# A change to a kernel

A Trainium2 kernel in raw Bass. Each change is traced through the code before it is run; then its result is given, and at the end why.

## The inputs

From the reference program:

~~~python
D_MODEL = 2048
BATCH = 1
SEQ = 128
DEPTH = 1
DEC_BATCH = 1
DEC_SEQ = 256
PAST_LEN = 128
GRID_W = 64
N_HEADS = 16
N_KV_HEADS = 4
HEAD_DIM = D_MODEL // N_HEADS
Q_WIDTH = N_HEADS * HEAD_DIM
KV_WIDTH = N_KV_HEADS * HEAD_DIM
HY_WIDTH = D_MODEL // 2
HY_SHORT_K = 3
HY_EMB_DIM = 33
HY_FILTER_HIDDEN = 64
HY_FAST_DECAY = 0.3
HY_SLOW_DECAY = 1.5
HY_DECAY_TARGET = 1e-2
N_BRANCH = 2
IN_WIDTH = Q_WIDTH + 2 * KV_WIDTH + 3 * HY_WIDTH + N_BRANCH * D_MODEL
N_EXPERTS = 16
EXPERT_FF = D_MODEL // 2
CAPACITY_FACTOR = 2
Q_BLOCK = 128
ROPE_THETA = 10000.0
NORM_EPS = 1e-6
kernel_name = 'hybrid_diffusion_attn_hyena_ec_step'
~~~

The reference program's inputs, by name, type and shape:

~~~text
x_prompt: float32 [1, 128, 2048]
x_sample: float32 [1, 256, 2048]
cache_k_ctx: float32 [1, 1, 128, 4, 128]
cache_v_ctx: float32 [1, 1, 128, 4, 128]
c: float32 [1, 2048]
c_ctx: float32 [2048]
w_ada: float32 [1, 2048, 12288]
b_ada: float32 [1, 12288]
g_pre_mix: float32 [1, 2048]
g_post_mix: float32 [1, 2048]
g_pre_ffn: float32 [1, 2048]
g_post_ffn: float32 [1, 2048]
w_in: float32 [1, 2048, 10240]
q_norm_g: float32 [1, 128]
k_norm_g: float32 [1, 128]
w_attn_o: float32 [1, 2048, 2048]
hy_conv_w: float32 [1, 3, 3072]
hy_conv_b: float32 [1, 3072]
hy_f1_w: float32 [1, 33, 64]
hy_f1_b: float32 [1, 64]
hy_sin_freq: float32 [1, 64]
hy_f2_w: float32 [1, 64, 64]
hy_f2_b: float32 [1, 64]
hy_f3_w: float32 [1, 64, 2048]
hy_skip: float32 [1, 1024]
w_hy_o: float32 [1, 1024, 2048]
w_out: float32 [1, 2048, 2048]
w_router: float32 [1, 2048, 16]
w_exp_gate: float32 [1, 16, 2048, 1024]
w_exp_up: float32 [1, 16, 2048, 1024]
w_exp_down: float32 [1, 16, 1024, 2048]
~~~

## The kernel

This version passes the check below. Parts that the changes do not touch are left out, as marked.

~~~python
from contextlib import ExitStack
import math
import numpy as np
import concourse.bass as bass
from concourse import mybir
F32 = mybir.dt.float32
ALU = mybir.AluOpType
ACT = mybir.ActivationFunctionType
AX_X = mybir.AxisListType.X
ds = bass.ds
P = 128
D = 2048
KT = D // P
NC_ = 512
HK = 8
TC, TL = 128, 256
T = TC + TL
TH = T // 2
MT = T // P
SEG = ((0, TC), (TC, T))
NH, NKV, HD = 16, 4, 128
GRP = NH // NKV
KVW = NKV * HD
# ... lines 24 to 29 stand in the diff
CAPC, CAPL = 2 * TC // NE, 2 * TL // NE
# ... lines 31 to 46 left out
C_COND, C_BADA, C_GPRE1, C_GPOST1, C_GPRE2, C_GPOST2, C_CW, C_CB, C_SKIP = 0, 32, 128, 144, 160, 176, 192, 264, 288
N_COLS = 296
# ... lines 49 to 52 left out
def build(nc, x_prompt, x_sample, cache_k, cache_v, cols, w_ada, w_in, qk_g, w_attn_o, f1_w, f_vec, f2_w,
# ... lines 54 to 56 left out
    with ctx:
        def sb(name, n):
            return ctx.enter_context(nc.sbuf_tensor(name, [P, n], F32))
        def sem(name):
            return ctx.enter_context(nc.semaphore(name))
        def view(t, off, *dims):
            n = int(np.prod(dims))
            v = t[:, off:off + n]
            if len(dims) == 1:
                return v
            names = "abcd"[:len(dims)]
            return v.rearrange(f"p ({' '.join(names)}) -> p {' '.join(names)}",
                               **{k: d for k, d in zip(names[1:], dims[1:])})
        ring_t = sb("ring", 4 * HK * NC_)
        RA, RB, RC = sb("RA", MT * D), sb("RB", MT * D), sb("RC", MT * D)
        RE, RF, RG = sb("RE", 2 * MT * D), sb("RF", 3072), sb("RG", 2048)
        KC = sb("KC", N_COLS + N_TABS)
        MODS = sb("MODS", 192 + 64 + 64)
        SM = sb("SM", 184)
        XX = sb("XX", 3840)
        ring = view(ring_t, 0, 4, HK, NC_)
        wide = view(ring_t, 0, 4, KT, 2 * P)
# ... lines 79 to 82 left out
        col = KC[:, 0:N_COLS]
# ... lines 84 to 95 left out
        hT = view(RB, 0, KT, T)
# ... lines 97 to 104 left out
        mixT = view(RC, 0, KT, T)
# ... lines 106 to 112 left out
        fv = view(RE, 11776, 3)
# ... lines 114 to 120 stand in the diff
        qN = [view(t, off, 4, MT, HD) for t, off in q_at]
# ... lines 122 to 132 left out
        t_a, t_b = view(RF, 1536, NC_), view(RF, 2048, NC_)
# ... lines 134 to 139 stand in the diff
        early_w, late_w = [view(RC, 4096 + j * 512, HYH, P) for j in range(4)], \
# ... lines 141 to 153 left out
        acc_c = [view(RG, 0, NC_), view(RG, NC_, NC_)]
        acc_b = [view(RG, 3 * NC_, NC_), view(RF, 2048, NC_)]
# ... lines 156 to 177 left out
        smx = view(SM, 20, MT)
# ... lines 179 to 185 stand in the diff
        MODS_AT = 384
        def bank(b, n=512, off=0, p0=0, p1=P):
            return PS[p0:p1, b, off:off + n]
        landed = [sem(f"landed{j}") for j in range(4)]
        blocks_used = sem("blocks_used")
        hy_tile, qkv_tile, wo_tile = (sem(n) for n in ("hy_tile", "qkv_tile", "wo_tile"))
        unit, unit_read, unit_added, unit_weights, mixed = (
            sem(n) for n in ("unit", "unit_read", "unit_added", "unit_weights", "mixed"))
        piece_in = [sem(f"piece_in{j}") for j in range(12)]
        piece_used, gu_done, down_done = sem("piece_used"), sem("gu_done"), sem("down_done")
# ... lines 196 to 203 stand in the diff
        sumsq1, xn1, xn1_a = (sem(n) for n in ("sumsq1", "xn1", "xn1_a"))
        means, roots = sem("means"), sem("roots")
        tr1, tr1_v, tr1_a, f_rev0 = sem("tr1"), sem("tr1_v"), sem("tr1_a"), sem("f_rev0")
        f_mm, f_arg, f_sin, f_taps, f_tapmm = (sem(n) for n in ("f_mm", "f_arg", "f_sin", "f_taps", "f_tapmm"))
        f_sumdiff, f_dft, f_spec_a, f_spec_v = (sem(n) for n in ("f_sumdiff", "f_dft", "f_spec_a", "f_spec_v"))
        mod1_read, conv_free, conv_mid = sem("mod1_read"), sem("conv_free"), sem("conv_mid")
        u_ready, u_tr, u_cp, u_dft, z_ready, z_inv, yh_done = (
            sem(n) for n in ("u_ready", "u_tr", "u_cp", "u_dft", "z_ready", "z_inv", "yh_done"))
        qkv_raw, qk_done = sem("qkv_raw"), sem("qk_done")
# ... lines 213 to 218 left out
        sig_ready, forms = sem("sig_ready"), sem("forms")
        one_ready, ada_used, acc_ready = sem("one_ready"), sem("ada_used"), sem("acc_ready")
# ... lines 221 to 230 left out
        facc_zero, xe_st, sc_st, e_silu, e_h, e_htr, e_hT, e_yc, e_sc, e_acc = (
            sem(n) for n in ("facc_zero", "xe_st", "sc_st", "e_silu", "e_h", "e_htr", "e_hT", "e_yc", "e_sc",
                             "e_acc"))
# ... lines 234 to 260 stand in the diff
            if p_:
# ... lines 262 to 268 left out
        def unit_at(which, p, j):
            return HEAD_UNITS.index((which, p, j)) + 1
        def sum_at(which, p, c):
            return HEAD_SUMS.index((which, p, c)) + 1
        def by_unit(n):
            return N_GH <= n < N_GA and not from_ada(n)
        def last_unit(n):
# ... lines 276 to 286 stand in the diff
        def home_of(e, q):
# ... lines 288 to 302 left out
        def block(w, h, c):
            return w[h * HK * P:(h + 1) * HK * P, ds(c * NC_, NC_)].rearrange("(k p) n -> p k n", p=P)
        def columns_of(w, c, s):
            return w[:, c * NC_ + s * 2 * P:c * NC_ + (s + 1) * 2 * P].rearrange("(k p) n -> p k n", p=P)
        blk = ctx.enter_context(nc.Block())
        @blk.sync
        def _(sp):
# ... lines 310 to 334 left out
            sp.dma_start(first_b, rows_of_first(6, 8)).then_inc(first_in, 16)
            turn(2, [(w_ada, 0, 2), (w_ada, 1, 2), (w_ada, 0, 6), (w_ada, 1, 6)])
# ... lines 337 to 369 stand in the diff
                else:
                    sp.wait_ge(blocks_used, by_pe(n - 4))
            def half_block(n, w, h, c):
                slot_free(n)
                sp.dma_start(ring[:, n % 4], block(w, h, c)).then_inc(landed[n % 4], 16)
# ... lines 375 to 386 stand in the diff
                half_block(N_GH + 5 * c + 3, w_hy_o, 0, c)
# ... lines 388 to 484 left out
        def _(pe):
            mm, trp = nc.tensor.matmul, nc.tensor.transpose
# ... lines 487 to 507 left out
            def ada_sums(b, acc=acc_c, to=None):
                pe.wait_ge(acc_ready, b - 7)
                for j in range(4):
# ... lines 511 to 532 stand in the diff
                        w = first_a[:, k, :]
# ... lines 534 to 541 left out
            def tokens(n, b0, lhs, free, free_at, done, then):
# ... lines 543 to 655 left out
            for c in range(4):
                last = first_channels(c, HK + 4, KT)
# ... lines 658 to 671 stand in the diff
                last.then_inc(u_tr, 1)
# ... lines 673 to 705 left out
                last.then_inc(at_trq, 1)
# ... lines 707 to 721 stand in the diff
                elif p == 5:
# ... lines 723 to 726 left out
                    u_tokens(1, 1, 5)
# ... lines 728 to 733 stand in the diff
                elif p == 9:
# ... lines 735 to 737 left out
                    inverse(0)
                elif p < 13:
                    inverse(p - 9)
                elif p < 16:
                    pe.wait_ge(z_ready, p - 10)
                    u_spectrum(1, p - 13)
                elif p == 16:
                    pe.wait_ge(z_ready, 6)
# ... lines 746 to 751 stand in the diff
                    pe.wait_ge(yh_done, 8)
# ... lines 753 to 756 left out
                    keys(2, 5)
# ... lines 758 to 771 stand in the diff
                pe.wait_ge(at_qT, h + 1)
# ... lines 773 to 785 left out
            def attend(h):
# ... lines 787 to 792 left out
                for kt in range(3):
# ... lines 794 to 806 stand in the diff
                elif p > 0:
                    pe.wait_ge(unit_read, unit_at(which, p - 1, 6 - j))
            def weights_of(p):
                return early_w if p < 3 else late_w
            def gate_units(p, j0, j1):
                n, w = gate_at(p), weights_of(p)
                for j in range(j0, j1):
                    bank_read("gate", p, j)
                    b = H0[j % 2]
                    if j == 0:
                        block_in(n)
                        last = product(b, quarter(n, 0, 0), lambda k: hT[:, k, 0:TH], True)
# ... lines 819 to 837 stand in the diff
# ... lines 838 to 840 left out
                for j in range(j0, j1):
                    bank_read("proj", p, j)
                    b = H1[j % 2]
                    if j == 0:
                        block_in(n)
                        last = product(b, part(0, 0), lambda k: hyT[:, k, 0:TH], True, HYH)
# ... lines 847 to 853 stand in the diff
                    elif j == 4:
                        last = product(b, part(0, 1), lambda k: hyT[:, k, TH:T], False, HYH)
# ... lines 856 to 862 stand in the diff
# ... lines 863 to 915 left out
            def proj_pair(p):
# ... lines 917 to 923 left out
                product(b0, quarter(n, 0, 0), lambda k: head(k)[:, 0:TH], True).then_inc(p_unit, 1)
# ... lines 925 to 931 stand in the diff
                pe.wait_ge(p_added, 3 * p + 1)
                product(b1, lambda k: p_w1[:, k, :], lambda k: o_s1[:, k, :], True).then_inc(p_unit, 1)
# ... lines 934 to 1219 left out
        def _(act):
# ... lines 1221 to 1271 left out
            def middle_tap(i):
                for j in range(4):
                    if j < 3:
                        act.wait_ge(hy_tile, i * 3 + (j + 1))
                    else:
                        act.wait_ge(blocks_used, i * 2 + (4 * B_HY + 2))
# ... lines 1278 to 1287 stand in the diff
                A(uN[:, m, half * NC_:(half + 1) * NC_], bank(b), ACT.Copy).then_inc(u_cp, 1)
# ... lines 1289 to 1344 left out
                act.nop().then_inc(at_exp, 1)
# ... lines 1346 to 1368 stand in the diff
                A(mixT[:, 2 * p + 1, :], mixT[:, 2 * p + 1, :], ACT.Tanh, scale=0.5).then_inc(sig_ready, 1)
# ... lines 1370 to 1535 left out
        def _(pool):
# ... lines 1537 to 1553 left out
            def head_roots(i):
# ... lines 1555 to 1571 stand in the diff
                add_units("gate", p, 11)
# ... lines 1573 to 1631 left out
        def _(dve):
# ... lines 1633 to 1705 left out
            def ada_half(h, tiles, acc, k0=0, k1=HK):
                for k in range(k0, k1):
                    kk, w = h * HK + k, tiles(k)
                    for c in range(2):
                        if kk == 0:
                            last = ts_(acc[c], w, cond[:, kk, c:c + 1], None, ALU.mult)
                        else:
                            last = stt(out=acc[c], in0=w, scalar=cond[:, kk, c:c + 1], in1=acc[c],
                                       op0=ALU.mult, op1=ALU.add)
                    if k == HK - 1:
                        last.then_inc(ada_used, 1)
                    dve.drain()
# ... lines 1718 to 1721 left out
            filter_spectrum(11)
# ... lines 1723 to 1730 stand in the diff
                    w = col[:, ds(i * 4 + (C_CW + 48 * tap + j), 1)]
                    for lo, hi in SEG:
                        a, b = (lo + 1, hi) if tap == 0 else (lo, hi - 1)
                        o = -1 if tap == 0 else 1
                        last = stt(out=hyT[:, ds(i * 4 + j, 1), a:b].rearrange("p o t -> p (o t)"),
                                   in0=bank(j, b - a, a + o), scalar=w,
                                   in1=hyT[:, ds(i * 4 + j, 1), a:b].rearrange("p o t -> p (o t)"),
                                   op0=ALU.mult, op1=ALU.add)
                    if tap == 0:
                        dve.drain()
                last.then_inc(conv_free, 1)
            def outer_taps(i):
                for j in range(4):
                    outer_tap(i, j)
            def gated_input(half):
                a, b = HYT + 4 * half, 2 * HYT + 4 * half
                dve.drain()
                tt(hyT[:, b:b + 4, :], hyT[:, b:b + 4, :], hyT[:, a:a + 4, :], ALU.mult).then_inc(u_ready, 1)
            def ada_fold(acc):
# ... lines 1750 to 1790 stand in the diff
# ... lines 1791 to 1805 left out
            def hyena_out(n):
                dve.wait_ge(z_inv, n + 1)
                dve.drain()
                stt(out=tmp[:, 0:T], in0=hyT[:, 2 * HYT + n, :], scalar=col[:, C_SKIP + n:C_SKIP + n + 1],
                    in1=bank(5, T), op0=ALU.mult, op1=ALU.add)
                dve.drain()
                tt(hyT[:, n, :], tmp[:, 0:T], hyT[:, n, :], ALU.mult).then_inc(yh_done, 1)
# ... lines 1813 to 1856 left out
            def qk_norm(i, raw):
                qk_squares(i, raw)
# ... lines 1859 to 1893 stand in the diff
                V.reduce_max(mx[:, p, 0:1], bank(B_S[0], 384), AX_X)
# ... lines 1895 to 1918 left out
            def ada_beside_heads(k0, k1):
                for k in range(k0, k1):
# ... lines 1921 to 1927 left out
                    if k % 16 == 15:
                        ada_fold(acc_c)
# ... lines 1930 to 1936 stand in the diff
                if p > 0:
                    dve.wait_ge(unit, unit_at("proj", p - 1, 3))
                b = wide[:, n % 4]
                for h in range(2):
                    ks = slice(h * HYH, (h + 1) * HYH)
                    tt(w[h], b[:, ks, P:2 * P], b[:, ks, 0:P], ALU.subtract)
                dve.drain()
                for h in range(2):
                    ks = slice(HK + h * HYH, HK + (h + 1) * HYH)
                    last = tt(w[2 + h], b[:, ks, P:2 * P], w[h], ALU.subtract)
                last.then_inc(unit_weights, 1)
# ... lines 1948 to 1979 left out
            def head_forms(form):
# ... lines 1981 to 1991 left out
                if form == 4:
# ... lines 1993 to 1999 stand in the diff
                tt(b[:, 0:HK, P:2 * P], b[:, HK:KT, P:2 * P], b[:, 0:HK, P:2 * P], ALU.subtract)
                tt(w2, b[:, HK:KT, P:2 * P], w1, ALU.subtract).then_inc(unit_weights, 1)
# ... lines 2002 to 2017 left out
            def merge_attn(p, j):
# ... lines 2019 to 2026 left out
                tt(mixT[:, 2 * p + j, :], mixT[:, 2 * p + j, :], sig_a[j], ALU.add).then_inc(mixed, 1)
            def ada_steps(p, k0, k1):
# ... lines 2029 to 2045 stand in the diff
# ... lines 2046 to 2366 left out
        lo, hi = math.log(1e-2) / 1.5, math.log(1e-2) / 0.3
# ... lines 2368 to 2423 left out
~~~

## The check

Each version is built for the chip and then run in the instruction-level simulator with its race detector on. The run must end, and the outputs must be finite and agree with the reference within bounds. A version can fail by a data race, a semaphore race, a deadlock, NaN or inf, wrong values, a read of memory that it has not written, or a refusal by the build. The simulator fills memory that was never written with NaN and refuses most reads of bytes that still belong to an earlier tile.

## Change 1, to the kernel above

~~~diff
--- before.py
+++ after.py
@@ -24,6 +24,7 @@
 HYW = D // 2
 HYT = HYW // P
 HYH = HYT // 2
+PAIRS = range(2, 12)
 PAST = 128
 NE = 16
 FF = D // 2
@@ -114,7 +115,6 @@
         hyT = view(RE, 0, 3 * HYT, T)
         first_a, first_b = view(RC, 0, 6, NC_), view(RF, 0, 2, NC_)
         first_c = view(RE, 9216, 4, NC_)
-        ada8 = [view(RE, 5120, HK, NC_), view(RE, 1536, 6, NC_), view(RF, 1024, 2, NC_)]
         uN = view(RE, 9216, MT, HYW)
         kN, vN = view(RE, 3072, MT, KVW), view(RE, 4608, MT, KVW)
         q_at = ((RF, 0), (RE, 6144), (RE, 7680), (RE, 9216))
@@ -134,6 +134,10 @@
         gain_b = view(RF, 2560, 2, HD)
         sig_a, y_a = [view(RA, 5760, T), view(RE, 11776, T)], [view(XX, 3072, T), view(XX, 3456, T)]
         h_s1, h_s2, h_s4 = view(XX, 0, HK, TH), view(XX, 1536, HK, TH), view(RA, 4224, HK, TH)
+        f_s3, f_s4 = view(RC, 0, HK, TH), view(RC, 1536, HK, TH)
+        f_w1, f_w2 = view(RF, 0, HK, P), view(RF, 1024, HK, P)
+        y_f = [view(XX, 3072, 2, T), view(RE, 11264, 2, T)]
+        spare_f = [view(RE, 9216 + j * TH, TH) for j in range(3)]
         u_s1, u_s2, u_s4 = view(XX, 3072, HYH, TH), view(RE, 3072, HYH, TH), view(RE, 3840, HYH, TH)
         y_h = [view(RG, 1024, T), view(RE, 11776, T)]
         spare = [view(RE, 10752, TH), view(RE, 10944, TH), view(RA, 5760, TH)]
@@ -179,7 +183,7 @@
         m8 = view(SM, 12, 8)
         rstd_r, ss_r = view(SM, 48, MT), view(SM, 51, MT)
         PS = ctx.enter_context(nc.psum_tensor("PS", [P, 8, 512], F32))
-        H0, H1, B_Q0, B_Q, B_S, B_P, B_O = (3, 5), (4, 2), 5, 6, (0, 1), (0, 1), 6
+        HY_B, H0, H1, B_Q0, B_Q, B_S, B_P, B_O = ((4, 5), (2, 3)), (3, 5), (4, 2), 5, 6, (0, 1), (0, 1), 6
         B_T, B_TR1 = (0, 1, 6, 7), (4, 5, 7)
         B_DOWN = ((2, 3), (0, 1), (2, 3), (0, 1))
         A0, A1 = (3, 5), (4, 0)
@@ -196,8 +200,7 @@
         small_in, x_in, filt_in, f3_in, dec_in, dft_in, inv_in, qk_in, cache_in, xres_in, wr_in = (
             sem(n) for n in ("small_in", "x_in", "filt_in", "f3_in", "dec_in", "dft_in", "inv_in", "qk_in",
                              "cache_in", "xres_in", "wr_in"))
-        first_in, third_in, ada8_in, ada8_hi, hT_ready = (
-            sem(n) for n in ("first_in", "third_in", "ada8_in", "ada8_hi", "hT_ready"))
+        first_in, third_in, hT_ready = (sem(n) for n in ("first_in", "third_in", "hT_ready"))
         xs_in = [sem("xs_in0"), sem("xs_in1")]
         out_done = sem("out_done")
         cond_ready, rows_copied, cols_done = sem("cond_ready"), sem("rows_copied"), sem("cols_done")
@@ -234,27 +237,33 @@
         y_half = sem("y_half")
         sumsq4, diag2_ready, g2_bc, g2_used, y_ready = (
             sem(n) for n in ("sumsq4", "diag2_ready", "g2_bc", "g2_used", "y_ready"))
-        IN_GA = 5 * KT // 2
+        IN_HEADS = 3 * len(PAIRS)
+        IN_GA = IN_HEADS + 5 * KT // 2
         MEAN_QK, MEAN_OUT, MEAN_ROUTER, MEAN_Y = 1, 6, 9, 10
         B_HY = ADA_A // 2
         N_QKV = 4 * (B_HY + 6)
-        N_GH = N_QKV + 16
+        N_GH = N_QKV + 24
         N_GA = N_GH + 20
         N_WO = N_GA + 24
         N_EX = N_WO + 8
         def from_ada(n):
-            if n < 4 * B_HY or n >= N_WO:
-                return False
+            if N_QKV <= n < N_GH:
+                return n % 4 >= 2
             if N_GH <= n < N_GA:
                 return (n - N_GH) % 5 in (1, 4)
             if N_GA <= n < N_WO:
                 return (n - N_GA) % 3 == 2
-            return n % 4 >= 2 and not N_QKV <= n < N_QKV + 8
+            return False
+        def no_load(n):
+            return N_QKV + 16 <= n < N_GH and n % 4 >= 2
+        def arrived(n):
+            return 16 * (n // 4) + (0, 16, -16, -16)[n % 4] - (32 if n % 4 >= 2 and n >= N_GH else 0)
         def gate_at(p):
             return N_GH + 5 * (p // 2) + p % 2 * 2
         def hyo_at(p):
             return N_GH + 5 * (p // 2) + 3
-        HEAD_UNITS, HEAD_SUMS = [], []
+        HEAD_UNITS = [("hyena", s_, j) for s_ in PAIRS for j in range(7)]
+        HEAD_SUMS = [("hyena", s_, c_) for s_ in PAIRS for c_ in (11, 22, 12)]
         for p_ in range(KT // 2):
             HEAD_UNITS += [("gate", p_, j) for j in range(4 if p_ else 5)]
             HEAD_SUMS += [("gate", p_, 11)]
@@ -276,11 +285,11 @@
             c, r = (n - N_GH) // 5, (n - N_GH) % 5
             return unit_at("proj", 2 * c + 1, 6) if r == 3 else unit_at("gate", 2 * c + r // 2, 6)
         def by_pe(n):
-            return sum(not from_ada(i) and not by_unit(i) for i in range(n + 1))
+            return 4 * B_HY + 2 + sum(not from_ada(i) and not by_unit(i) for i in range(N_QKV, n + 1))
         def by_dve(n):
-            return sum(from_ada(i) for i in range(n + 1))
+            return 8 + sum(from_ada(i) and not no_load(i) for i in range(N_QKV, n + 1))
         def qkv_at(i):
-            return N_QKV + 2 * i + 2 * max(0, i - 4)
+            return N_QKV + 4 * i
         QKV_ORDER = (4, 5, 0, 1, 2, 3)
         RING, SUMS, ROWS, SELS, OUTS = [0, 1, 2, 3, 4, 5, 6, 7], [8, 9, 10], [11, 12, 13], [14, 15], [16]
         HOMES = RING + SUMS + ROWS + SELS + OUTS + RING + SUMS + ROWS + SELS + RING + ROWS + RING + ROWS + RING + ROWS[:1] + RING
@@ -337,33 +346,46 @@
             sp.wait_ge(f_tapmm, 4 * MT)
             sp.dma_start(first_c, rows_of_first(8, 12)).then_inc(third_in, 16)
             turn(3, [(w_ada, 0, 3), (w_ada, 1, 3), (w_ada, 0, 7), (w_ada, 1, 7)])
-            def rows_of_ada8(k0, k1):
-                return w_ada[k0 * P:k1 * P, 8 * NC_:9 * NC_].rearrange("(k p) n -> p k n", p=P)
-            sp.wait_ge(f_dft, 12)
-            sp.dma_start(ada8[0], rows_of_ada8(0, 8)).then_inc(ada8_in, 16)
             sp.wait_ge(blocks_used, 4 * B_HY - 2)
             sp.dma_start(ring[:, 1, 0:4, :], rows_of_first(12, 16)).then_inc(landed[1], 16)
-            sp.dma_start(ada8[1], rows_of_ada8(8, 14)).then_inc(ada8_hi, 16)
-            sp.dma_start(ada8[2], rows_of_ada8(14, 16)).then_inc(ada8_hi, 16)
-            sp.wait_ge(blocks_used, 4 * B_HY - 3)
-            sp.dma_start(ring[:, 0], block(w_in, 0, 7)).then_inc(landed[0], 16)
-            for h in range(2):
-                sp.wait_ge(blocks_used, 4 * B_HY - 1 + h)
-                sp.dma_start(ring[:, 2 + h], block(w_ada, h, 9)).then_inc(landed[2 + h], 16)
-            sp.wait_ge(blocks_used, 2 + 4 * B_HY)
-            sp.dma_start(ring[:, 1], block(w_in, 1, 7)).then_inc(landed[1], 16)
-            def hyena_turn(i):
-                sp.wait_ge(blocks_used, i * 2 + (4 * B_HY - 1))
-                sp.dma_start(ring[:, 0], block(w_in, 0, i + 6)).then_inc(landed[0], 16)
-                for h in range(2):
-                    sp.wait_ge(ada_used, i * 2 + (h - 1))
-                    sp.dma_start(ring[:, 2 + h], block(w_ada, h, i + 8)).then_inc(landed[2 + h], 16)
-                sp.wait_ge(blocks_used, i * 2 + 4 * B_HY)
-                sp.dma_start(ring[:, 1], block(w_in, 1, i + 6)).then_inc(landed[1], 16)
-            with sp.Fori(2, 6) as i:
-                hyena_turn(i)
+            def hyena_pair(s):
+                if s == 2:
+                    sp.wait_ge(blocks_used, 4 * B_HY - 3)
+                elif s == 3:
+                    sp.wait_ge(blocks_used, 4 * B_HY + 2)
+                else:
+                    sp.wait_ge(unit, unit_at("hyena", s - 2, 6))
+                sp.dma_start(wide[:, s % 2], columns_of(w_in, 6 + s // 2, s % 2)).then_inc(landed[s % 2], 16)
+            def hyena_ada(b, h):
+                if b == 8:
+                    sp.wait_ge(blocks_used, 4 * B_HY - 1 + h)
+                else:
+                    sp.wait_ge(ada_used, 2 * (b - 9) + h + 1)
+                sp.dma_start(ring[:, 2 + h], block(w_ada, h, b)).then_inc(landed[2 + h], 16)
+            hyena_pair(2)
+            hyena_ada(8, 0)
+            hyena_ada(8, 1)
+            hyena_pair(3)
+            hyena_ada(9, 0)
+            hyena_pair(4)
+            hyena_ada(9, 1)
+            hyena_pair(5)
+            hyena_pair(6)
+            hyena_ada(10, 0)
+            hyena_pair(7)
+            hyena_ada(10, 1)
+            hyena_pair(8)
+            hyena_pair(9)
+            hyena_ada(11, 0)
+            hyena_pair(10)
+            hyena_ada(11, 1)
+            hyena_pair(11)
             def slot_free(n):
-                if from_ada(n - 4):
+                if N_QKV <= n < N_QKV + 2:
+                    sp.wait_ge(unit, unit_at("hyena", 10 + n - N_QKV, 6))
+                elif n < N_QKV + 4:
+                    sp.wait_ge(ada_used, 7 + n - (N_QKV + 2))
+                elif from_ada(n - 4):
                     sp.wait_ge(ada_used, by_dve(n - 4))
                 elif by_unit(n - 4):
                     sp.wait_ge(unit, last_unit(n - 4))
@@ -375,12 +397,30 @@
             def two_tiles(n, w, c, s):
                 slot_free(n)
                 sp.dma_start(wide[:, n % 4], columns_of(w, c, s)).then_inc(landed[n % 4], 16)
-            for i in range(6):
-                for h in range(2):
-                    half_block(qkv_at(i) + h, w_in, h, QKV_ORDER[i])
-                if i >= 4:
-                    for h in range(2):
-                        half_block(qkv_at(i) + 2 + h, w_ada, h, 10 + i)
+            def of_qkv(i, h):
+                half_block(qkv_at(i) + h, w_in, h, QKV_ORDER[i])
+            def of_ada(b, h):
+                half_block(qkv_at(b - 12) + 2 + h, w_ada, h, b)
+            of_qkv(0, 0)
+            of_ada(12, 0)
+            of_qkv(0, 1)
+            of_ada(12, 1)
+            of_qkv(1, 0)
+            of_ada(13, 0)
+            of_qkv(1, 1)
+            of_ada(13, 1)
+            of_qkv(2, 0)
+            of_qkv(2, 1)
+            of_ada(14, 0)
+            of_qkv(3, 0)
+            of_ada(14, 1)
+            of_qkv(3, 1)
+            of_qkv(4, 0)
+            of_ada(15, 0)
+            of_qkv(4, 1)
+            of_ada(15, 1)
+            of_qkv(5, 0)
+            of_qkv(5, 1)
             for c in range(4):
                 two_tiles(N_GH + 5 * c, w_in, 16 + c, 0)
                 half_block(N_GH + 5 * c + 1, w_ada, 0, 16 + c)
@@ -511,22 +551,7 @@
                     last = mm(bank(7, 2, to + 2 * j) if to else PS[:, 6, ds(b * 8 + 2 * j, 2)], acc[0][:, paired(j)], halves, start=True, stop=True)
                 last.then_inc(cols_done, 1)
             def block_in(n):
-                pe.wait_ge(landed[n % 4], 16 * (n // 4) + (16 if n % 4 == 1 else 0))
-            def channels(i, sums=None):
-                for h in range(2):
-                    pe.wait_ge(landed[h], (i + B_HY) * 16 + 16 * h)
-                    for c in range(4):
-                        if h == 0:
-                            pe.wait_ge(conv_free, i * 4 + (c + 1))
-                        for k in range(HK):
-                            last = mm(bank(c, T), ring[:, h, k, c * P:(c + 1) * P],
-                                      hT[:, h * HK + k, :], start=(h == 0 and k == 0),
-                                      stop=(h == 1 and k == HK - 1))
-                        if h == 1 and c < 3:
-                            last.then_inc(hy_tile, 1)
-                        if sums is not None and h == 0 and c == 1:
-                            ada_sums(sums)
-                    last.then_inc(blocks_used, 1)
+                pe.wait_ge(landed[n % 4], arrived(n))
             def first_channels(c, k0, k1):
                 for k in range(k0, k1):
                     if k < 6:
@@ -658,14 +683,51 @@
                 if c < 3:
                     last.then_inc(hy_tile, 1)
             last.then_inc(blocks_used, 2)
+            def quarter(n, h, c):
+                return lambda k: wide[:, n % 4, h * HK + k, c * P:(c + 1) * P]
+            def product(b, w, x, start, kn=HK):
+                for k in range(kn):
+                    last = mm(bank(b, TH), w(k), x(k), start=start and k == 0, stop=k == kn - 1,
+                              skip_group_check=not start)
+                return last
+            def hyena_units(s):
+                n = s % 2
+                for j in range(7):
+                    if j >= 2:
+                        pe.wait_ge(unit_read, unit_at("hyena", s, j - 2))
+                    elif s >= 4:
+                        pe.wait_ge(unit_read, unit_at("hyena", s - 2, 6 - j))
+                    elif s == 3:
+                        pe.wait_ge(conv_free, 4)
+                    b = HY_B[s % 2][j % 2]
+                    if j == 0:
+                        pe.wait_ge(landed[n], 16 * (B_HY + s // 2 + n))
+                        last = product(b, quarter(n, 0, 0), lambda k: hT[:, k, 0:TH], True)
+                    elif j == 1:
+                        last = product(b, quarter(n, 1, 0), lambda k: hT[:, HK + k, 0:TH], True)
+                    elif j == 2:
+                        pe.wait_ge(forms, 1)
+                        pe.wait_ge(unit_weights, 3 * (s - 2) + 1)
+                        last = product(b, lambda k: f_w2[:, k, :], lambda k: h_s2[:, k, :], False)
+                    elif j == 3:
+                        last = product(b, lambda k: f_w1[:, k, :], lambda k: h_s1[:, k, :], True)
+                    elif j == 4:
+                        pe.wait_ge(unit_weights, 3 * (s - 2) + 2)
+                        last = product(b, quarter(n, 0, 1), lambda k: f_s3[:, k, :], False)
+                    elif j == 5:
+                        last = product(b, quarter(n, 1, 1), lambda k: f_s4[:, k, :], False)
+                    else:
+                        pe.wait_ge(unit_weights, 3 * (s - 2) + 3)
+                        last = product(b, quarter(n, 1, 0), lambda k: hT[:, HK + k, TH:T], False)
+                    last.then_inc(unit, 1)
             pe.wait_ge(one_ready, 2)
-            channels(1)
-            ada_sums(8, acc_b)
-            channels(2, sums=9)
+            for s in PAIRS:
+                hyena_units(s)
+                if s == 5:
+                    ada_sums(8)
+                elif s == 8:
+                    ada_sums(9, acc_b)
             ada_sums(10)
-            with pe.Fori(3, 6) as i:
-                channels(i)
-                ada_sums(i + 8)
             def u_tokens(half, m, b):
                 for c in range(4):
                     last = trp(bank(b, P, c * P), hyT[:, 2 * HYT + half * 4 + c, m * P:(m + 1) * P], ident)
@@ -707,15 +769,17 @@
             def beside_qkv(p):
                 if p == 0:
                     pe.wait_ge(u_ready, 1)
+                    pe.wait_ge(unit_read, unit_at("hyena", 10, 6))
                     u_tokens(0, 0, 4)
                 elif p == 1:
                     u_tokens(0, 1, 5)
                 elif p == 2:
-                    pe.wait_ge(conv_free, 28)
+                    pe.wait_ge(unit_read, unit_at("hyena", 11, 6))
                     u_tokens(0, 2, 3)
                 elif p == 3:
                     pe.wait_ge(u_cp, 3)
                     u_spectrum(0, 0)
+                    ada_sums(11, acc_b)
                 elif p == 4:
                     pe.wait_ge(u_ready, 2)
                     u_tokens(1, 0, 5)
@@ -728,6 +792,7 @@
                 elif p == 7:
                     pe.wait_ge(z_ready, 2)
                     u_spectrum(0, 2)
+                    ada_sums(12)
                 elif p == 8:
                     pe.wait_ge(u_cp, 5)
                     u_tokens(1, 2, 5)
@@ -746,6 +811,8 @@
                     inverse(4)
                 elif p < 20:
                     inverse(p - 12)
+                    if p == 17:
+                        ada_sums(13)
                 elif p == 24:
                     pe.wait_ge(qk_done, 1)
                     pe.wait_ge(cache_in, 32)
@@ -758,14 +825,14 @@
                 elif p == 28:
                     pe.wait_ge(at_kT, 2)
                     keys(3, 3)
-                elif p == 32:
+                elif p == 26 + 1:
                     ada_sums(14)
                 elif p == 34:
                     pe.wait_ge(at_kT, 4)
                     queries(0)
             for i in range(6):
-                tokens(qkv_at(i), 0, hT, conv_free if i == 0 else qkv_raw,
-                       (lambda m: 25 + m) if i == 0 else (lambda m: 3 * (i - 1) + m + 1),
+                tokens(qkv_at(i), 0, hT, unit_read if i == 0 else qkv_raw,
+                       (lambda m: unit_at("hyena", 11 if m == 2 else 10, 6)) if i == 0 else (lambda m: 3 * (i - 1) + m + 1),
                        qkv_tile, lambda h, m: beside_qkv(6 * i + 3 * h + m))
             def scores(h):
                 g = h // GRP
@@ -794,13 +861,6 @@
                     last = mm(bank(B_O, TL, TC), vcN[:, g] if kt == 2 else vN[:, 1 + kt, g],
                               probT[:, kt * 256:(kt + 1) * 256], start=kt == 0, stop=kt == 2)
                 last.then_inc(at_o, 1)
-            def quarter(n, h, c):
-                return lambda k: wide[:, n % 4, h * HK + k, c * P:(c + 1) * P]
-            def product(b, w, x, start, kn=HK):
-                for k in range(kn):
-                    last = mm(bank(b, TH), w(k), x(k), start=start and k == 0, stop=k == kn - 1,
-                              skip_group_check=not start)
-                return last
             def bank_read(which, p, j):
                 if j >= 2:
                     pe.wait_ge(unit_read, unit_at(which, p, j - 2))
@@ -819,19 +879,19 @@
                     elif j == 1:
                         last = product(b, quarter(n, 1, 0), lambda k: hT[:, HK + k, 0:TH], True)
                     elif j == 2:
-                        pe.wait_ge(forms, 1)
-                        pe.wait_ge(unit_weights, 5 * p + 1)
+                        pe.wait_ge(forms, 2)
+                        pe.wait_ge(unit_weights, IN_HEADS + 5 * p + 1)
                         last = product(b, lambda k: w[2 + k // HYH][:, k % HYH, :], lambda k: h_s2[:, k, :], False)
                     elif j == 3:
                         last = product(b, lambda k: w[k // HYH][:, k % HYH, :], lambda k: h_s1[:, k, :], True)
                     elif j == 4:
-                        pe.wait_ge(forms, 2)
-                        pe.wait_ge(unit_weights, 5 * p + 2)
+                        pe.wait_ge(forms, 3)
+                        pe.wait_ge(unit_weights, IN_HEADS + 5 * p + 2)
                         last = product(b, quarter(n, 0, 1), lambda k: hT[:, k, TH:T], False)
                     elif j == 5:
                         last = product(b, quarter(n, 1, 1), lambda k: h_s4[:, k, :], False)
                     else:
-                        pe.wait_ge(unit_weights, 5 * p + 3)
+                        pe.wait_ge(unit_weights, IN_HEADS + 5 * p + 3)
                         last = product(b, quarter(n, 1, 0), lambda k: hT[:, HK + k, TH:T], False)
                     last.then_inc(unit, 1)
             def proj_units(p, j0, j1):
@@ -847,7 +907,7 @@
                     elif j == 1:
                         last = product(b, part(1, 0), lambda k: hyT[:, HYH + k, 0:TH], True, HYH)
                     elif j == 2:
-                        pe.wait_ge(unit_weights, 5 * p + 4)
+                        pe.wait_ge(unit_weights, IN_HEADS + 5 * p + 4)
                         last = product(b, lambda k: w[1][:, k, :], lambda k: u_s2[:, k, :], False, HYH)
                     elif j == 3:
                         last = product(b, lambda k: w[0][:, k, :], lambda k: u_s1[:, k, :], True, HYH)
@@ -856,7 +916,7 @@
                     elif j == 5:
                         last = product(b, part(1, 1), lambda k: u_s4[:, k, :], False, HYH)
                     else:
-                        pe.wait_ge(unit_weights, 5 * p + 5)
+                        pe.wait_ge(unit_weights, IN_HEADS + 5 * p + 5)
                         last = product(b, part(1, 0), lambda k: hyT[:, HYH + k, TH:T], False, HYH)
                     last.then_inc(unit, 1)
             pe.wait_ge(qkv_raw, 18)
@@ -925,7 +985,7 @@
                 if p > 0:
                     pe.wait_ge(p_added, 3 * p)
                 product(b1, quarter(n, 1, 0), lambda k: head(HK + k)[:, 0:TH], True).then_inc(p_unit, 1)
-                pe.wait_ge(forms, 3)
+                pe.wait_ge(forms, 4)
                 pe.wait_ge(unit_weights, IN_GA + 4 * p + 3)
                 pe.wait_ge(p_copied, 4 * p + 1)
                 product(b0, lambda k: p_w2[:, k, :], lambda k: o_s2[:, k, :], False).then_inc(p_unit, 1)
@@ -1278,10 +1338,40 @@
                     A(hyT[:, ds(i * 4 + j, 1), :], bank(j, T), ACT.Identity,
                       bias=col[:, ds(i * 4 + (C_CB + j), 1)],
                       scale=col[:, ds(i * 4 + (C_CW + 24 + j), 1)]).then_inc(conv_mid, 1)
+            def read_units(which, p, j0, j1):
+                if which == "hyena":
+                    dst, x, b = [y_f[p % 2][:, 0, :], y_f[p % 2][:, 1, :]], spare_f, HY_B[p % 2]
+                elif which == "gate":
+                    dst, x, b = [mixT[:, 2 * p, :], mixT[:, 2 * p + 1, :]], spare, H0
+                else:
+                    dst, x, b = y_h, spare, H1
+                to = (dst[0][:, 0:TH], x[0], dst[1][:, 0:TH], dst[1][:, TH:T], x[1], x[2], dst[0][:, TH:T])
+                for j in range(j0, j1):
+                    act.wait_ge(unit, unit_at(which, p, j))
+                    if which == "hyena" and j == 0 and p >= 4:
+                        act.wait_ge(conv_free, 2 * p - 2)
+                    if which == "proj" and j == 0 and p > 0:
+                        act.wait_ge(mixed, 2 * p)
+                    if j in (1, 4, 5):
+                        code = {1: 11, 4: 22, 5: 12}[j]
+                        before = [i + 1 for i in range(sum_at(which, p, code) - 1) if HEAD_SUMS[i][2] == code]
+                        if before:
+                            act.wait_ge(unit_added, before[-1])
+                    if which == "gate" and j == 6:
+                        A(to[j], bank(b[j % 2], TH), ACT.Tanh, scale=0.5).then_inc(unit_read, 1)
+                    else:
+                        A(to[j], bank(b[j % 2], TH), ACT.Copy).then_inc(unit_read, 1)
+            def middle_taps(s):
+                act.wait_ge(unit_read, unit_at("hyena", s, 6))
+                for i in range(2):
+                    tile = 2 * s + i
+                    act.wait_ge(unit_added, sum_at("hyena", s, 12 if i else 11))
+                    A(hyT[:, tile, :], y_f[s % 2][:, i, :], ACT.Identity, bias=col[:, C_CB + tile:C_CB + tile + 1],
+                      scale=col[:, C_CW + 24 + tile:C_CW + 25 + tile]).then_inc(conv_mid, 1)
             middle_tap(0)
-            act.wait_ge(acc_ready, 1)
-            with act.Fori(1, 6) as i:
-                middle_tap(i)
+            for s in PAIRS:
+                read_units("hyena", s, 0, 7)
+                middle_taps(s)
             def u_copy(n, b):
                 half, m = n // MT, n % MT
                 act.wait_ge(u_tr, n + 1)
@@ -1346,23 +1436,6 @@
             def head_out(h):
                 act.wait_ge(at_o, h + 1)
                 A(qN[h // 4][:, h % 4, :, :].rearrange("p m d -> p (m d)"), bank(B_O, T), ACT.Copy).then_inc(at_oc, 1)
-            def read_units(which, p, j0, j1):
-                dst = [mixT[:, 2 * p, :], mixT[:, 2 * p + 1, :]] if which == "gate" else y_h
-                b = H0 if which == "gate" else H1
-                to = (dst[0][:, 0:TH], spare[0], dst[1][:, 0:TH], dst[1][:, TH:T], spare[1], spare[2], dst[0][:, TH:T])
-                for j in range(j0, j1):
-                    act.wait_ge(unit, unit_at(which, p, j))
-                    if which == "proj" and j == 0 and p > 0:
-                        act.wait_ge(mixed, 2 * p)
-                    if j in (1, 4, 5):
-                        last = sum_at(which, p, {1: 11, 4: 22, 5: 12}[j]) - 1
-                        before = [i + 1 for i in range(last) if HEAD_SUMS[i][2] == {1: 11, 4: 22, 5: 12}[j]]
-                        if before:
-                            act.wait_ge(unit_added, before[-1])
-                    if which == "gate" and j == 6:
-                        A(to[j], bank(b[j % 2], TH), ACT.Tanh, scale=0.5).then_inc(unit_read, 1)
-                    else:
-                        A(to[j], bank(b[j % 2], TH), ACT.Copy).then_inc(unit_read, 1)
             def half_tanh(p):
                 act.wait_ge(unit_added, sum_at("gate", p, 12))
                 A(mixT[:, 2 * p, 0:TH], mixT[:, 2 * p, 0:TH], ACT.Tanh, scale=0.5)
@@ -1555,17 +1628,26 @@
                 pool.wait_ge(means, i + (MEAN_QK + 1))
                 g_.tensor_tensor(rstd, ss, neghalf, ALU.pow).then_inc(roots, 1)
             def add_units(which, p, c):
-                dst = [mixT[:, 2 * p, :], mixT[:, 2 * p + 1, :]] if which == "gate" else y_h
+                if which == "hyena":
+                    dst, x = [y_f[p % 2][:, 0, :], y_f[p % 2][:, 1, :]], spare_f
+                elif which == "gate":
+                    dst, x = [mixT[:, 2 * p, :], mixT[:, 2 * p + 1, :]], spare
+                else:
+                    dst, x = y_h, spare
                 if c == 11:
                     pool.wait_ge(unit_read, unit_at(which, p, 1))
-                    d, x = dst[0][:, 0:TH], spare[0]
+                    d, x = dst[0][:, 0:TH], x[0]
                 elif c == 22:
                     pool.wait_ge(unit_read, unit_at(which, p, 4))
-                    d, x = dst[1][:, TH:T], spare[1]
+                    d, x = dst[1][:, TH:T], x[1]
                 else:
                     pool.wait_ge(unit_read, unit_at(which, p, 5))
-                    d, x = dst[1][:, 0:TH], spare[2]
+                    d, x = dst[1][:, 0:TH], x[2]
                 g_.tensor_tensor(d, d, x, ALU.add).then_inc(unit_added, 1)
+            for s in PAIRS:
+                add_units("hyena", s, 11)
+                add_units("hyena", s, 22)
+                add_units("hyena", s, 12)
             for i in range(4):
                 head_roots(i)
             for p in range(KT // 2):
@@ -1723,8 +1805,6 @@
             modulate_a(2)
             modulate_a(3)
             dve.drain()
-            dve.wait_ge(f_spec_a, 6)
-            V.memset(SM[:, 121:122], 0.0).then_inc(conv_free, 4)
             def outer_tap(i, j):
                 dve.wait_ge(conv_mid, i * 4 + (j + 1))
                 for tap in range(2):
@@ -1750,41 +1830,75 @@
                 tt(acc[0][0:64, :], acc[0][0:64, :], acc[0][64:128, :], ALU.add)
                 dve.drain()
                 tt(acc[0][64:128, :], acc[1][0:64, :], acc[1][64:128, :], ALU.add).then_inc(acc_ready, 1)
-            def ada_rows(b, slot, load):
-                if b is not None:
-                    dve.wait_ge(cols_done, b)
-                for h in range(2):
-                    dve.wait_ge(landed[slot + h], load)
-                    ada_half(h, lambda k: ring[:, slot + h, k, :], acc_c)
-                ada_fold(acc_c)
-            def ada_load(b, n):
-                ada_rows(b, n % 4, 16 * (n // 4))
+            def outer_taps_of(s):
+                for i in range(2):
+                    tile = 2 * s + i
+                    dve.wait_ge(conv_mid, tile + 1)
+                    for tap in range(2):
+                        w = col[:, C_CW + 48 * tap + tile:C_CW + 48 * tap + tile + 1]
+                        for lo, hi in SEG:
+                            a, b = (lo + 1, hi) if tap == 0 else (lo, hi - 1)
+                            o = -1 if tap == 0 else 1
+                            last = stt(out=hyT[:, tile, a:b], in0=y_f[s % 2][:, i, a + o:b + o], scalar=w,
+                                       in1=hyT[:, tile, a:b], op0=ALU.mult, op1=ALU.add)
+                        if tap == 0:
+                            dve.drain()
+                    last.then_inc(conv_free, 1)
+            def ada_steps_of(b, k0, k1, acc=acc_c, before=None):
+                for k in range(k0, k1):
+                    h = k // HK
+                    if k == 0:
+                        dve.wait_ge(cols_done, b if before is None else before)
+                    if k % HK == 0:
+                        n = qkv_at(b - 12) + 2 + h
+                        dve.wait_ge(landed[2 + h], arrived(n) if b >= 12 else 16 * (B_HY + b - 7))
+                    ada_half(h, lambda i: ring[:, 2 + h, i, :], acc, k % HK, k % HK + 1)
+                    if k == KT - 1:
+                        ada_fold(acc)
+            def hyena_steps(k0, k1):
+                for k in range(k0, k1):
+                    b = 8 + k // KT
+                    ada_steps_of(b, k % KT, k % KT + 1, acc_b if b % 2 else acc_c, max(8, b - 1))
+            def hyena_forms():
+                tt(h_s1, hT[:, 0:HK, TH:T], hT[:, HK:KT, TH:T], ALU.add)
+                dve.drain()
+                tt(h_s2, h_s1, hT[:, 0:HK, 0:TH], ALU.subtract)
+                dve.wait_ge(blocks_used, 4 * B_HY - 3)
+                tt(f_s3, hT[:, 0:HK, 0:TH], hT[:, 0:HK, TH:T], ALU.subtract)
+                dve.drain()
+                tt(f_s4, hT[:, HK:KT, 0:TH], h_s2, ALU.subtract).then_inc(forms, 1)
+            def hyena_weights(s):
+                b = wide[:, s % 2]
+                dve.wait_ge(landed[s % 2], 16 * (B_HY + s // 2 + s % 2))
+                if s > 2:
+                    dve.wait_ge(unit, unit_at("hyena", s - 1, 3))
+                tt(f_w1, b[:, 0:HK, P:2 * P], b[:, 0:HK, 0:P], ALU.subtract)
+                dve.drain()
+                tt(f_w2, b[:, HK:KT, P:2 * P], f_w1, ALU.subtract).then_inc(unit_weights, 1)
+                tt(b[:, 0:HK, P:2 * P], b[:, HK:KT, P:2 * P], b[:, 0:HK, P:2 * P], ALU.subtract)\
+                    .then_inc(unit_weights, 1)
+                dve.drain()
+            def fourth_hyena(s):
+                b = wide[:, s % 2]
+                dve.wait_ge(unit, unit_at("hyena", s, 1))
+                tt(b[:, HK:KT, 0:P], b[:, HK:KT, 0:P], f_w2, ALU.subtract).then_inc(unit_weights, 1)
+                dve.drain()
             dve.wait_ge(cond_ready, 3)
-            dve.wait_ge(ada8_in, 16)
-            ada_half(0, lambda k: ada8[0][:, k, :], acc_b, 0, 4)
-            outer_taps(0)
-            ada_half(0, lambda k: ada8[0][:, k, :], acc_b, 4, HK)
-            dve.wait_ge(ada8_hi, 32)
-            ada_half(1, lambda k: ada8[1][:, k, :] if k < 6 else ada8[2][:, k - 6, :], acc_b)
-            ada_fold(acc_b)
-            for h in range(2):
-                dve.wait_ge(landed[2 + h], 16 * B_HY + 16)
-                ada_half(h, lambda k: ring[:, 2 + h, k, :], acc_c, 0, 4)
-                if h == 0:
-                    outer_tap(1, 0)
+            hyena_forms()
+            hyena_weights(2)
+            for s in PAIRS:
+                if s == 2:
+                    outer_taps(0)
                 else:
-                    outer_tap(1, 2)
-                ada_half(h, lambda k: ring[:, 2 + h, k, :], acc_c, 4, HK)
-                if h == 0:
-                    outer_tap(1, 1)
-            ada_fold(acc_c)
-            outer_tap(1, 3)
-            with dve.Fori(2, 5) as i:
-                ada_rows(i + 8, 2, i * 16 + 16 * B_HY)
-                outer_taps(i)
-            gated_input(0)
-            ada_load(13, N_QKV - 2)
-            outer_taps(5)
+                    outer_taps_of(s - 1)
+                fourth_hyena(s)
+                hyena_steps(6 * (s - 2), 6 * (s - 2) + 3)
+                if s == 10:
+                    gated_input(0)
+                if s < 11:
+                    hyena_weights(s + 1)
+                hyena_steps(6 * (s - 2) + 3, 6 * (s - 2) + 6)
+            outer_taps_of(11)
             gated_input(1)
             def product(half, j):
                 hs = slice(half * NC_, (half + 1) * NC_)
@@ -1859,35 +1973,51 @@
                 for m in range(MT):
                     qk_rotate(i, m)
                 qk_ready()
+            hyena_steps(60, 64)
+            ada_steps_of(12, 0, 12)
             product(0, 0)
+            ada_steps_of(12, 12, KT)
             product(0, 1)
             dve.wait_ge(qk_in, 32)
+            dve.wait_ge(cols_done, 12)
             gained_rope(1)
             qk_norm(0, 0)
             product(0, 2)
             gained_rope(0)
-            for n in range(4):
-                hyena_out(n)
-            for j in range(3):
-                product(1, j)
-            for n in range(4, 8):
-                hyena_out(n)
+            ada_steps_of(13, 0, 6)
+            hyena_out(0)
+            ada_steps_of(13, 6, 10)
+            hyena_out(1)
+            ada_steps_of(13, 10, 14)
+            hyena_out(2)
+            ada_steps_of(13, 14, KT)
+            hyena_out(3)
+            product(1, 0)
+            ada_steps_of(14, 0, 3)
+            product(1, 1)
+            ada_steps_of(14, 3, 6)
+            product(1, 2)
+            ada_steps_of(14, 6, 9)
+            hyena_out(4)
+            ada_steps_of(14, 9, 13)
+            hyena_out(5)
+            ada_steps_of(14, 13, KT)
+            hyena_out(6)
+            hyena_out(7)
             qk_norm(1, 6)
+            ada_steps_of(15, 0, HK)
             qk_norm(2, 9)
-            ada_load(14, qkv_at(4) + 2)
-            qk_norm(3, 12)
-            tt(h_s1, hT[:, 0:HK, TH:T], hT[:, HK:KT, TH:T], ALU.add)
             tt(u_s1, hyT[:, 0:HYH, TH:T], hyT[:, HYH:HYT, TH:T], ALU.add)
             dve.drain()
-            tt(h_s2, h_s1, hT[:, 0:HK, 0:TH], ALU.subtract)
             tt(hyT[:, 0:HYH, TH:T], hyT[:, 0:HYH, 0:TH], hyT[:, 0:HYH, TH:T], ALU.subtract)
-            dve.drain()
             tt(h_s4, hT[:, HK:KT, 0:TH], h_s2, ALU.subtract)
             dve.wait_ge(at_kT, 4)
             dve.wait_ge(out_done, 32)
             tt(u_s2, u_s1, hyT[:, 0:HYH, 0:TH], ALU.subtract)
             dve.drain()
             tt(u_s4, hyT[:, HYH:HYT, 0:TH], u_s2, ALU.subtract).then_inc(forms, 1)
+            ada_steps_of(15, HK, KT)
+            qk_norm(3, 12)
             def maxima(h):
                 p = h % 2
                 dve.wait_ge(at_s, h + 1)
@@ -1930,7 +2060,7 @@
             STEPS = (2, 4, 4, 6) + (4,) * 12
             STEP_AT = [sum(STEPS[:t]) for t in range(KT + 1)]
             def in_ring(n):
-                dve.wait_ge(landed[n % 4], 16 * (n // 4) + (16 if n % 4 == 1 else 0))
+                dve.wait_ge(landed[n % 4], arrived(n))
             def pair_weights(p):
                 n, w = gate_at(p), early_w if p < 3 else late_w
                 in_ring(n)
@@ -1993,7 +2123,7 @@
                     last.then_inc(forms, 1)
                 dve.drain()
             def three_weights(n, w1, w2):
-                dve.wait_ge(landed[n % 4], 16 * (n // 4) + (16 if n % 4 == 1 else 0))
+                dve.wait_ge(landed[n % 4], arrived(n))
                 b = wide[:, n % 4]
                 tt(w1, b[:, 0:HK, P:2 * P], b[:, 0:HK, 0:P], ALU.subtract)
                 dve.drain()
@@ -2029,17 +2159,11 @@
                 n = N_GA + 3 * p + 2
                 if k0 == 0:
                     dve.wait_ge(cols_done, 20 + p // 2)
-                    dve.wait_ge(landed[n % 4], 16 * (n // 4) + (16 if n % 4 == 1 else 0))
+                    dve.wait_ge(landed[n % 4], arrived(n))
                 ada_half(p % 2, lambda k: ring[:, n % 4, k, :], acc_c, k0, k1)
                 if k1 == HK and p % 2:
                     ada_fold(acc_c)
-            dve.wait_ge(cols_done, 15)
-            for h in range(2):
-                in_ring(qkv_at(5) + 2 + h)
-                ada_half(h, lambda k: ring[:, 2 + h, k, :], acc_c)
-                if h == 0:
-                    pair_weights(0)
-            ada_fold(acc_c)
+            pair_weights(0)
             for t in range(KT):
                 p = t // 2
                 if t % 2 == 0 and t > 0:
~~~

### Trace

1. The diff, hunk by hunk.
 - Constants and views: `PAIRS = range(2, 12)`; `ada8` goes; `f_s3`/`f_s4` in RC 0..3072; `f_w1`/`f_w2` in RF 0..2048; `y_f` in XX 3072 and RE 11264; `spare_f` in RE 9216.
 - Banks: `HY_B` = (4,5),(2,3).
 - Semaphores: `ada8_in` and `ada8_hi` go.
 - Counts: `IN_HEADS`, `N_GH`, `from_ada`, `no_load`, `arrived`, `by_pe`, `by_dve`, `qkv_at`, and hyena entries in the unit lists.
 - SP: `hyena_pair`/`hyena_ada` replace `hyena_turn`; `slot_free` gets new cases; the qkv and ada loads are interleaved.
 - PE: `channels` goes, `hyena_units` comes; `ada_sums` calls move; `forms` and `unit_weights` waits shift.
 - ACT: `read_units` moves up and `middle_taps` comes. Pool: `add_units("hyena", ...)`.
 - DVE: `hyena_forms`, `hyena_weights`, `fourth_hyena`, `hyena_steps`, `ada_steps_of`, and a new order among the qkv work.

2. Ring base values. The turns make four loads per slot, and `middle_tap` waits `4 * B_HY + 2` for the first channel block. The old `channels(1)` waited `(1 + B_HY) * 16` on slot 0 and 16 more on slot 1. `N_QKV = 4 * (B_HY + 6)`. With B_HY written as B, landed[0] stands at 16B after the turns. landed[1] stands at 16B+16 once `rows_of_first(12, 16)` lands.

3. Does `hyena_weights` wait for the right load? For s=2 it waits `16 * (B_HY + s // 2 + s % 2)` = 16B+16 on slot 0, the first pair load there. For s=3 it is 16B+32 on slot 1, which is rows plus the first pair. For s=4 it is 16B+32 on slot 0, and for s=5 16B+48 on slot 1. For s=11 it is 16B+96. Each equals the sum of loads up to that pair, so the counts are exact.

4. Do qkv and later loads continue those counts? Slot 0 ends the pairs at 16B+80, and `arrived(N_QKV)` is 16(B+6) = 16B+96, one more load. Slot 1 goes from 16B+96 to 16B+112, matching its +16 term. Slots 2 and 3 get blocks 8..11, reaching 16B+64; `arrived(N_QKV+2)` is 16B+80. Blocks 12..15 bring them to 16B+128. In each of these slots two numbers have no load, and n = N_GH+2 gives 16(B+12)-48 = 16B+144. That agrees.

5. `ada_used` counts. `ada_half` increments when `k == HK - 1`, so each block gives two: at its step 7 and its step 15. The removed wait `i * 2 + (h - 1)` at i=2, h=0 was 3, for block 10 over block 9's first half. Block 8 gave 1 and 2, so the count starts from zero. The new `2 * (b - 9) + h + 1` is 1 for (9,0), 2 for (9,1), 3 for (10,0). `by_dve(N_QKV+2)` = 9 follows the eight of blocks 8..11. The values are right; the order of the waits is a separate matter.

6. Accumulators. `hyena_steps` uses `acc_b` for odd blocks and waits `max(8, b - 1)`. Block 10 in `acc_c` needs the sums of 8, count 9. Block 11 in `acc_b` needs the sums of 9, count 10. PE calls `ada_sums(8)`, `ada_sums(9, acc_b)`, `ada_sums(10)`, `ada_sums(11, acc_b)`, which matches the buffers.

7. SP is one in-order stream and its waits block everything behind them. Its order is: pair 2, ada (8,0), (8,1), pair 3, ada (9,0), pair 4, ada (9,1), pair 5, pair 6, ada (10,0), pair 7, ada (10,1), pair 8, pair 9, ada (11,0), pair 10, ada (11,1), pair 11. The DVE loop for each s is: taps, `fourth_hyena(s)`, steps 6(s-2)..+2, `hyena_weights(s + 1)`, steps +3..+5. Does each DVE wait sit after what SP needs?
 - Trip s=2: steps 0,1,2, then `hyena_weights(3)`, then steps 3,4,5. Pair 3 waits `4 * B_HY + 2`, a PE count, so it is issued without DVE help.
 - Trip s=3: steps 6,7,8. Step 7 completes block 8's first half, so `ada_used` = 1 and ada (9,0) goes out. Pair 4 waits unit ("hyena", 2, 6), whose weights came from `fourth_hyena(2)`; PE reaches it. Pair 4 is issued, `hyena_weights(4)` passes, then steps 9,10,11.
 - Trip s=4: `hyena_steps(12, 15)` runs steps 12,13,14. Then comes `hyena_weights(5)`, and steps 15,16,17 follow only after it.

8. What does `hyena_weights(5)` wait for? `dve.wait_ge(landed[s % 2], ...)` is landed[1] >= 16B+48. Only pair 5 can supply that; landed[1] then holds 16B+32 from rows plus pair 3. SP's next instruction after pair 4 is `hyena_ada(9, 1)`, whose wait is `ada_used` >= 2. The second increment is made at step 15 (h=1, k=7 in `ada_half`), which DVE runs only after `hyena_weights(5)`. So SP waits for DVE's step 15, and DVE waits for the load that SP issues behind that wait.

9. Can anything else break the cycle? `ada_used` is incremented only in `ada_half`, printed, on DVE, and step 7 is its only completed half so far. `landed[1]` gets no increment from another printed place, and its exact totals in steps 3 and 4 leave no spare one. PE finishes pair 4's units and stops at pair 5, at `pe.wait_ge(landed[n], ...)`, the same load. ACT and Pool follow PE. The wait cycle does not depend on timing.

10. Do the other ada loads have this shape? Step 23 for ada (10,0) is in s=5's second half, behind `hyena_weights(6)`, and pair 6 is issued ahead. Step 31 for (10,1) is in s=7's first half, behind `hyena_weights(7)`; pair 7 is ahead. Step 39 for (11,0) is behind `hyena_weights(9)`; pair 9 is ahead. Step 47 for (11,1) is in s=9's second half, behind `hyena_weights(10)`; pair 10 is ahead. Only (9,1) stands in front of the pair it needs.

11. Remaining places. `f_s3`/`f_s4` over `first_a` are preceded by `blocks_used` >= `4 * B_HY - 3`; whether that covers first_channels' reads rests on left-out lines. `f_w1` over `first_b` shares that question. The matmul operands are SBUF views and the outputs 192 floats of a PSUM bank, legal. `y_f[0]` is rewritten at p>=4 only after `conv_free` 2p-2, which is the taps of s=p-2: for p=4, 4 from `outer_taps(0)` plus 2 from s=2 is 6, equal to 2·4-2. `forms` shifts by one everywhere printed.

12. Weighing: the SP/DVE cycle at `hyena_ada(9, 1)` is certain on every schedule and comes early in the hyena phase, before any output. The unprinted `first_a` ordering is only a possibility. The run is expected to stop with SP, DVE and PE waiting on each other.

Verdict before the run: it deadlocks (chance of passing: 3 in 100).

### Result

The version deadlocked.

~~~text
DeadlockException: Deadlock detected!
simulate(): machine quiescent with 52 timeline(s) still parked — deadlock:
  core 0 I-110: parked on SemWait { wait: SyncWait { sync_type: semaphore, id: 202, ant_name: Some("ada_used"), wait_mode: sem_ge_imm, wait_value: Some(2), wait_reg: None }, receive_overhead_ns: 0 }
  core 0 I-1294: parked on SemWait { wait: SyncWait { sync_type: semaphore, id: 101, ant_name: Some("landed1"), wait_mode: sem_ge_imm, wait_value: Some(112), wait_reg: None }, receive_overhead_ns: 29 }
  core 0 I-7286: parked on SemWait { wait: SyncWait { sync_type: semaphore, id: 108, ant_name: Some("unit"), wait_mode: sem_ge_imm, wait_value: Some(22), wait_reg: None }, receive_overhead_ns: 4 }
[cut]
~~~

## Trying a fix

Step 8's cycle: `ada_used` 2 is SP's `hyena_ada(9, 1)`, `landed1` 112 pair 5. A further slip: `z_ready` 5 at p 15 needs `product(1, 1)`, behind `cols_done` 14 from p 17; and perhaps, its calls being left out, `u_copy(2)` overwrites `y_f[1]` at RE 11264 without waiting for `outer_taps_of(11)`. The message is cut.

~~~diff
--- before.py
+++ after.py
@@ -369,6 +369,6 @@
             hyena_ada(9, 0)
             hyena_pair(4)
+            hyena_pair(5)
             hyena_ada(9, 1)
-            hyena_pair(5)
             hyena_pair(6)
             hyena_ada(10, 0)
@@ -776,4 +776,5 @@
                 elif p == 2:
                     pe.wait_ge(unit_read, unit_at("hyena", 11, 6))
+                    pe.wait_ge(conv_free, 24)
                     u_tokens(0, 2, 3)
                 elif p == 3:
@@ -807,4 +808,6 @@
                     pe.wait_ge(z_ready, p - 10)
                     u_spectrum(1, p - 13)
+                    if p == 14:
+                        ada_sums(13)
                 elif p == 16:
                     pe.wait_ge(z_ready, 6)
@@ -812,6 +815,4 @@
                 elif p < 20:
                     inverse(p - 12)
-                    if p == 17:
-                        ada_sums(13)
                 elif p == 24:
                     pe.wait_ge(qk_done, 1)
~~~

Pair 5 needs only pair 3's units, so DVE reaches step 15 and frees the slot. At p 14 block 13 can fold without later PE work, and its sums release block 14 before p 15. `conv_free` ends at 4 + 20 = 24, after the last reads of `y_f[1]`. Bank 6 is likely free at p 14, as after the spectra at p 3 and 7. Left-out users of XX, RC and banks 4 and 5 remain the main risk. Chance of passing: 64 in 100.

The patched version passed the check.

The run bears out that the first cycle is gone; the patched version was not run on a chip. Swapping pair 5 and (9,1) cures it. Moving `ada_sums(13)` was not tested alone. "without waiting" for `u_copy(2)` is a guess: its calls are left out and may be ordered. The wait for `conv_free` 24 may therefore be superfluous.

## Why change 1 failed

On an in-order stream, a load that another engine needs must not stand behind a wait that only that engine's later work can satisfy. The rule comes from the code. Before the change, DVE in the hyena loop waited only for slots 2 and 3; the `w_in` blocks in slots 0 and 1 were awaited by PE alone. `hyena_weights` added DVE as a reader of those slots.

A chip would hang too: the Trainium skill's page on debugging hangs names unsatisfiable semaphore waits as a cause. Not run on a chip.

The trace in hindsight. The verdict was right, by the real cause; step 8 decided it, and the recounts in steps 3, 5 and 10 hold. The message settles that no left-out line supplies the missing count, which step 9 took from printed lines only. Step 11 left the `first_a` order open; the passing run reported no race there.

The trace missed a second, later cycle, likely and shown by no run: `ada_steps_of(14, 0, 3)` waits for the sums that PE reaches only after its wait at p = 15. That `product(1, 1)` gives the fifth `z_ready` rests on left-out lines. The patched version lacks the cycle, since `ada_sums(13)` runs at p == 14. Nor did the trace weigh `y_f[1]` against `uN`, which share RE from 11264; whether a left-out line orders them is open.

To carry over. When loads on one in-order queue are reordered among waits on several engines, check for each wait whether the instruction that satisfies it stands, on its own engine, behind a wait for a load issued later on that queue. Repeat this for every later phase where work was interleaved anew, and for waits between two compute engines as well, also after a first cycle is found.
